# A change to a kernel

A Trainium2 kernel in raw Bass. Each change is traced through the code before it is run; then its result is given, and at the end why.

## The inputs

From the reference program:

~~~python
D_MODEL = 1024
BATCH = 1
SEQ = 256
DEPTH = 2
HEAD_DIM = 64
N_MIX_HEADS = D_MODEL // HEAD_DIM
A_Q_HEADS = N_MIX_HEADS // 2
A_KV_HEADS = 2
B_Q_HEADS = N_MIX_HEADS - A_Q_HEADS
B_KV_HEADS = 2
MIX_WIDTH = (A_Q_HEADS + B_Q_HEADS) * HEAD_DIM
QA_W = A_Q_HEADS * HEAD_DIM
KVA_W = A_KV_HEADS * HEAD_DIM
QB_W = B_Q_HEADS * HEAD_DIM
KVB_W = B_KV_HEADS * HEAD_DIM
IN_WIDTH = QA_W + 2 * KVA_W + QB_W + 2 * KVB_W
SPLITS = [QA_W, QA_W + KVA_W, QA_W + 2 * KVA_W, QA_W + 2 * KVA_W + QB_W,
          QA_W + 2 * KVA_W + QB_W + KVB_W]
BLOCK = 128
WINDOW = 128
GRID_W = 64
ROPE_THETA = 10000.0
ROPE_FREQS = HEAD_DIM // 4
PEER_HEADS = 8
PEER_NKEYS = 128
PEER_EXPERTS = PEER_NKEYS * PEER_NKEYS
PEER_DKEY = 256
PEER_TOPK = 16
PEER_CHUNK = 128
DEEPNORM_ALPHA = (2.0 * DEPTH) ** 0.25
DEEPNORM_BETA = (8.0 * DEPTH) ** -0.25
LN_EPS = 1e-5
RMS_EPS = 1e-6
NEG_INF = -1e30
DEPTH_2 = 1
MEM_LEN = 256
CONV_WIDTH = D_MODEL // 2
CONV_K = 3
ATT_HEADS = 8
KV_GROUPS = 2
def setup_inputs(seed=0):
    out = dict(first_inputs(seed))
    for name, value in second_inputs(seed + 1).items():
        if name != "x":
            out[name + "_2"] = value
    return out
def setup_inputs(seed=0):
    import zlib
    import numpy as np
    out = dict(_drawn_inputs(seed))
    spreads = {}
    factors = {'qn_g': 8.0,
     'kn_g': 7.188,
     'sink': 8.0,
     'gn_a_g': 3.714,
     'gn_b_g': 5.013,
     'pe_kc_2': 7.963}
    for name, (base, spread) in spreads.items():
        noise = np.random.default_rng([zlib.crc32(name.encode()), seed]).standard_normal(out[name].shape)
        drawn = base * np.exp(spread * noise) if base else spread * noise
        out[name] = __import__('jax').numpy.asarray(drawn.astype(out[name].dtype))
    for name, factor in factors.items():
        out[name] = (out[name] * factor).astype(out[name].dtype)
    return out
~~~

## The kernel

This version passes the check below. Parts that the changes do not touch are left out, as marked.

~~~python
import math
import numpy as np
import concourse.bass as bass
from concourse import mybir
from contextlib import ExitStack
P = 128
D = 1024
S = 256
DEPTH = 2
KB = D // P
TT = S // P
HD = 64
CW = 256
CHUNK = KB * CW
N_IN, N_O, N_WQ = 6, 4, 8
NK = 128
QW = CHUNK // 4
NPAIR = NK // 2
PH, TOPK = 8, 16
N_CONV, N_PROJ2 = 6, 6
P2W = 1304
NCMP = 15
# ... lines 23 to 28 left out
ARENA = NK * S
# ... lines 30 to 32 left out
def build(nc, A, out):
    F32, U32, I32, F32R = mybir.dt.float32, mybir.dt.uint32, mybir.dt.int32, mybir.dt.float32r
    ALU, ACT, AX = mybir.AluOpType, mybir.ActivationFunctionType, mybir.AxisListType
    MUL, ADD, SUB, MAX = ALU.mult, ALU.add, ALU.subtract, ALU.max
    ctx = ExitStack()
    with ctx:
        def sb(name, shape, dt=F32):
            return ctx.enter_context(nc.sbuf_tensor(name, shape, dt))
        def sem(name):
            return ctx.enter_context(nc.semaphore(name))
        arena = sb("arena", [P, ARENA])
# ... lines 44 to 54 left out
        ring = sb("ring", [P, 2, CHUNK])
        h = sb("h", [P, TT, D])
        wh = sb("wh", [P, 4, QW], F32R)
        wl = sb("wl", [P, 4, QW], F32R)
# ... lines 59 to 65 left out
        iota = sb("iota", [P, P])
        iota16 = sb("iota16", [P, TOPK])
# ... lines 68 to 77 left out
        qTc = region(28672, 2, S)
        scc = region(29184, 4, NK)
        scr = region(29696, 4, NK)
        s16 = region(30208, PH, 4 * TOPK)
        i16 = region(30720, PH, 4 * TOPK)
# ... lines 83 to 85 left out
        cand = peer_k[:, 0:2, :].rearrange("p t (i k) -> p t i k", i=1)[:, :, 0, :]
        candr = peer_k[:, 2:4, :].rearrange("p t (i k) -> p t i k", i=1)[:, :, 0, :]
        oneh = peer_k[:, 4:6, :].rearrange("p a b -> p (a b)").rearrange("p (a b) -> p a b", b=TOPK)
        t16 = sb("t16", [P, TT * TOPK])
        p16 = sb("p16", [P, TT * TOPK], U32)
        pj = sb("pj", [P, 2, TT * TOPK], U32)
        pf = sb("pf", [P, 2, TT * TOPK])
        sel = sb("sel", [P, 3, TT, PH * TOPK])
        selT = sb("selT", [P, 3, S])
# ... lines 95 to 101 stand in the diff
            return PS[:, 2 * s:2 * s + 2, :].rearrange("p a b -> p (a b)")
        acc = PS[:, 4:8, :].rearrange("p (t c) n -> p t (c n)", t=TT)
        chunk_in = [sem(f"chunk_in{s}") for s in (0, 1)]
        high_ready = [sem(f"high_ready{q}") for q in range(4)]
        parts_ready = [sem(f"parts_ready{q}") for q in range(4)]
        parts_free = [sem(f"parts_free{q}") for q in range(4)]
        xh_ready = [sem(f"xh_ready{s}") for s in (0, 1)]
        chunk_free = [sem(f"chunk_free{s}") for s in (0, 1)]
        act_full = [sem(f"act_full{s}") for s in (0, 1)]
        dve_full = [sem(f"dve_full{s}") for s in (0, 1)]
        slot_free = [sem(f"slot_free{s}") for s in (0, 1)]
# ... lines 113 to 124 left out
        sinkarg_ready, sinkexp_ready = sem("sinkarg_ready"), sem("sinkexp_ready")
        vals_ready = sem("vals_ready")
# ... lines 127 to 134 stand in the diff
        acc_ready = sem("acc_ready")
        h_ready = sem("h_ready")
# ... lines 137 to 148 left out
        dve_own, act_own, pool_own = sem("dve_own"), sem("act_own"), sem("pool_own")
# ... lines 150 to 199 left out
        qxT = region(4096, KB, S)
        kxT = region(6144, KB, S)
        vx = region(8192, TT, D)
# ... lines 203 to 206 left out
        def _(sp):
            def stream(src, n):
                with sp.Fori(0, n // 2) as i:
                    for s in (0, 1):
                        sp.wait_ge(chunk_free[s], 1)
                        sp.sem_inc(chunk_free[s], -1)
                        sp.dma_start(ring[:, s, :], src(2 * i + s)).then_inc(chunk_in[s], 16)
            def gain(at, *rows, block2=False):
                sp.wait_ge(gain_free[at], 1)
                sp.sem_inc(gain_free[at], -1)
                dst = (gains0, gains1, gains2)[at + block2 * at]
                for i, g in enumerate(rows):
                    sp.dma_start(dst[:, i, 0:g.shape[-1]],
                                 g.partition_broadcast(P)).then_inc(gain_in[2 * at + i], 16)
            for s in (0, 1):
                sp.sem_inc(chunk_free[s], 1)
            gain(0, A["ln_in_g"], A["ln_in_b"])
            with sp.Fori(0, DEPTH) as l:
# ... lines 225 to 227 left out
                sp.dma_start(ropeA[:, :, :, :], A["c_ropeA"]).then_inc(rope_in, 16)
                gain(1, A["gn_g"][l])
                sp.dma_start(biasB[:, :, :, :], A["c_biasB"]).then_inc(bias_in, 16)
                sp.wait_ge(keys_free, 1)
                sp.sem_inc(keys_free, -1)
                sp.dma_start(peer_k[:, :, :], A["peer_keys"][l]).then_inc(keys_in, 16)
# ... lines 234 to 241 left out
            gain(1, A["norm_mix_pre_2"], block2=True)
            stream(lambda c: A["w_in_2"][c], N_CONV + N_PROJ2)
            gain(0, A["norm_attn_out_2"])
            stream(lambda c: A["w1_2"][c], 8)
            gain(1, A["norm_mix_post_2"], block2=True)
            stream(lambda c: A["w_out_2"][c], 4)
            gain(0, A["norm_x_pre_2"])
            stream(lambda c: A["w_q_x_2"][c], 4)
            gain(1, A["norm_mem_2"], block2=True)
            stream(lambda c: A["w_kv_x_2"][c], 8)
            gain(0, A["norm_x_post_2"])
            stream(lambda c: A["w_o_x_2"][c], 4)
            gain(1, A["norm_ffn_pre_2"], block2=True)
            stream(lambda c: A["w_gate_up_2"][c], NFB)
            gain(0, A["norm_ffn_post_2"])
            stream(lambda c: A["w_down_2"][c], NFB // 2 - 1)
            sp.wait_ge(chunk_free[0], 1)
            sp.sem_inc(chunk_free[0], -1)
            sp.dma_start(ring[:, 0, :], A["w_down_2"][NFB // 2 - 1]).then_inc(chunk_in[0], 16)
# ... lines 261 to 265 left out
        def _(pool):
            def own(ins):
                ins.then_inc(pool_own, 1)
                pool.wait_ge(pool_own, 1)
                pool.sem_inc(pool_own, -1)
# ... lines 271 to 288 left out
            power(TT)
# ... lines 290 to 307 stand in the diff
                power(16)
                power(16)
                low_parts(N_O)
                power(TT)
                low_parts(N_WQ)
# ... lines 313 to 327 stand in the diff
            for i, (dst, src) in enumerate((
                    (causal[:, :, :], A["c_causal"]), (cmpbias[:, :, :], A["c_cmpbias"]),
                    (cmpmask[:, :, :], A["c_cmpmask"]), (hmask[:, :], A["c_hmask"]),
                    (peT[:, :, :], A["pe_2"]), (convw[:, :, :], A["conv_2"]),
                    (w2k[:, :, :, :], A["w2_2"]), (invf[:, :], A["c_invf"].partition_broadcast(P)))):
                pool.dma_start(dst, src).then_inc(consts_in[i], 16)
            pool.dma_start(pos_f[:, :].bitcast(I32), A["pos_2"]).then_inc(consts_in[8], 16)
# ... lines 335 to 341 left out
            pool.dma_start(memr[:, :, :], A["mem_2"][0].rearrange("(t p) d -> p t d", p=P)).then_inc(mem_in, 16)
# ... lines 343 to 352 left out
        def _(pe):
# ... lines 354 to 356 left out
            def transposes(s, full, pairs):
                pe.wait_ge(slot_free[s], 1)
                pe.sem_inc(slot_free[s], -1)
                for dst, src in pairs:
                    n = src.shape[0]
                    last = pe.transpose(dst, src, ident[0:n, 0:n])
                last.then_inc(full[s], 1)
            def to_xT(src):
# ... lines 365 to 370 left out
            def rows_by_chunk(s, full, width=CW):
                pe.wait_ge(slot_free[s], 1)
                pe.sem_inc(slot_free[s], -1)
                for q in range(4):
                    pe.wait_ge(parts_ready[q], 1)
                    pe.sem_inc(parts_ready[q], -1)
                    for t in range(TT):
                        for k in range(2):
                            for i, (x, w) in enumerate(((xh, wh), (xh, wl), (xl, wh))):
                                last = pe.matmul(PS[:, 2 * s + t, 0:width], x[:, 2 * q + k, t * P:(t + 1) * P],
# ... lines 381 to 385 left out
            def chunk_by_cols(s, full):
                pe.wait_ge(slot_free[s], 1)
                pe.sem_inc(slot_free[s], -1)
                for q in range(4):
                    pe.wait_ge(parts_ready[q], 1)
                    pe.sem_inc(parts_ready[q], -1)
                    for b in range(2):
                        for k in range(2):
                            for i, (w, x) in enumerate(((wh, xh), (wh, xl), (wl, xh))):
                                last = pe.matmul(PS[:, 2 * s + b, 0:S],
# ... lines 396 to 404 left out
            def attention(units, score, sums=None, value=None):
# ... lines 406 to 420 left out
                for u in range(units):
# ... lines 422 to 433 left out
                    for r in range(4):
                        for o, v in value(u, s, r):
                            for st in range(TT):
                                last = pe.matmul(o, prT[:, u % 2, 2 * r + st, :], v(st), start=st == 0,
# ... lines 438 to 441 left out
            with pe.Fori(0, DEPTH):
                to_xT(h)
                loop2(N_IN, rows_by_chunk, dve_full)
                for ab in (1, 0):
                    pe.wait_ge(src_ready, 1)
                    pe.sem_inc(src_ready, -1)
                    for t in range(TT):
                        src = proj[:, t, 768:1408] if ab else qkr[:, t, :]
# ... lines 450 to 465 left out
                with pe.Fori(0, N_WQ // 2) as i:
                    for s in (0, 1):
# ... lines 468 to 471 left out
                        for t in range(TT):
                            for p in range(2):
                                last = pe.matmul(PS[:, 2, (2 * t + p) * NK:(2 * t + p + 1) * NK],
                                                 qTc[:, p, t * P:(t + 1) * P],
                                                 peer_k[:, 2 * i + s, p * NK:(p + 1) * NK], start=True, stop=True)
                        last.then_inc(dve_full[1], 1)
                pe.wait_ge(keys_in, 16)
                pe.sem_inc(keys_in, -16)
                def experts():
                    for j in range(2):
                        pe.wait_ge(slot_free[j], 1)
                        pe.sem_inc(slot_free[j], -1)
                        for q in (2 * j, 2 * j + 1):
                            pe.wait_ge(parts_ready[q], 1)
                            pe.sem_inc(parts_ready[q], -1)
                            for k in range(4):
                                at = 4 * (q % 2) + k
                                for i, (w, x) in enumerate(((wh, xh), (wh, xl), (wl, xh))):
                                    last = pe.matmul(PS[:, 2 * j, 0:S], w[:, q, k * P:(k + 1) * P], x[:, at, :],
                                                     start=at + i == 0, stop=at + i == 9)
                            if q % 2 == 0:
                                last.then_inc(parts_free[q], 1)
                        last.then_inc(act_full[j], 1)
# ... lines 495 to 498 left out
                for t in range(TT):
                    transposes(t, dve_full, [(ps2(t)[:, i * P:(i + 1) * P], sel[:, i, t, :]) for i in range(3)])
                with pe.Fori(0, S // 8):
# ... lines 502 to 515 stand in the diff
                                  start=True, stop=False)
                def weigh(end=False):
                    for j in range(2):
                        pe.wait_ge(wst_ready[j], 1)
                        pe.sem_inc(wst_ready[j], -1)
                        for c in range(2):
                            q = 2 * j + c
                            pe.wait_ge(parts_ready[q], 1)
                            pe.sem_inc(parts_ready[q], -1)
                            for t in range(TT):
                                for i, (x, w) in enumerate(((0, wh), (0, wl), (1, wh))):
                                    last = pe.matmul(acc[:, t, c * 512:(c + 1) * 512],
                                                     wst[x][:, j, t * P:(t + 1) * P], w[:, q, :],
                                                     start=False, stop=end and j == 1 and i == 2)
                            if c == 0:
                                last.then_inc(parts_free[q], 1)
                        last.then_inc(wst_used[j], 1)
# ... lines 533 to 546 left out
            for kv in range(2):
# ... lines 548 to 551 left out
                for c in range(4):
# ... lines 553 to 555 left out
                    for hb in range(2):
                        for j in range(8):
                            last = pe.matmul(PS[:, 2 * kv + hb, 0:2 * NCMP],
# ... lines 559 to 573 left out
            for g in range(2):
                for hb in range(2):
                    last = pe.matmul(PS[0:NCMP, 0, g * HD:(g + 1) * HD], hidT[:, 0, hb, g * NCMP:(g + 1) * NCMP],
# ... lines 577 to 580 left out
            for hb in range(2):
                last = pe.matmul(PS[0:120, 2, 0:HD], hidx[:, hb, :], w2k[:, 1, hb, :], start=hb == 0, stop=hb == 1)
# ... lines 583 to 645 left out
            for c in range(NFB // 2):
# ... lines 647 to 649 left out
                for b in range(2):
                    for t in range(TT):
                        for q in range(2):
                            last = pe.matmul(acc[:, t, q * 512:(q + 1) * 512], ffT[:, 2 * c + b, t * P:(t + 1) * P],
                                             ring[:, s, b * D + q * 512:b * D + (q + 1) * 512],
                                             start=c + b == 0, stop=c + b == NFB // 2, skip_group_check=True)
                if c == NFB // 2 - 1:
                    last.then_inc(acc_ready, 1)
                else:
                    last.then_inc(chunk_free[s], 1)
        @block.scalar
        def _(act):
            def high(s, q):
# ... lines 663 to 667 left out
                act.activation(wh[:, q, :], ring[:, s, q * QW:(q + 1) * QW], ACT.Copy).then_inc(high_ready[q], 1)
            def high_parts(n, between=None, result=None):
                for q in range(4):
                    high(0, q)
                if between:
                    between()
                def chunk(c, s):
                    for q in range(3):
                        high(s, q)
                    if result:
                        result(c - 1, 1 - s)
                    high(s, 3)
                with act.Fori(0, n // 2 - 1) as i:
                    chunk(2 * i + 1, 1)
                    chunk(2 * i + 2, 0)
# ... lines 683 to 693 stand in the diff
                    act.wait_ge(act_full[t], 1)
                    act.sem_inc(act_full[t], -1)
                    act.activation(xh[:, k0:k0 + nk, t * P:(t + 1) * P],
                                   ps2(t)[:, 0:nk * P].rearrange("p (k n) -> p k n", k=nk),
                                   ACT.Copy).then_inc(xh_ready[t], 1)
            def halves(s):
                return PS[:, 2 * s:2 * s + 2, 0:CW]
# ... lines 701 to 720 left out
            act.dma_start(h[:, :, :], A["x"][0].rearrange("(t p) d -> p t d", p=P)).then_inc(x_in, 16)
            act.dma_start(qkg[:, :, :], A["qk_g"].partition_broadcast(P)).then_inc(consts_in[20], 16)
            act.dma_start(sinks[:, :, :], A["sink"].partition_broadcast(P)).then_inc(consts_in[21], 16)
            for q in range(4):
                act.sem_inc(parts_free[q], 1)
            with act.Fori(0, DEPTH):
                high_parts(N_IN, to_xT)
                for ab in (1, 0):
                    for t in range(TT):
                        evac(t, qkT[:, ab, 0:5, t * P:(t + 1) * P],
# ... lines 731 to 741 stand in the diff
                    high(s, 0)
# ... lines 743 to 758 left out
                experts(NPAIR - 1, 1)
                expert(NPAIR - 1, 1, 0)
                expert(NPAIR - 1, 1, 1)
                act.drain().then_inc(gelu_done, 1)
# ... lines 763 to 768 stand in the diff
                act.wait_ge(ang_ready, 1)
# ... lines 770 to 779 left out
            for kv in range(2):
                act.wait_ge(act_full[kv], 1)
                act.sem_inc(act_full[kv], -1)
                act.sem_inc(chunk_free[1], 1)
# ... lines 784 to 788 left out
            act.wait_ge(act_full[0], 1)
            act.sem_inc(act_full[0], -1)
            act.activation(kcT[0:HD, 0:NCMP], PS[0:HD, 0, 0:NCMP], ACT.Copy)
            act.activation(kcT[HD:P, NCMP:2 * NCMP], PS[HD:P, 0, 0:NCMP], ACT.Copy).then_inc(slot_free[0], 1)
# ... lines 793 to 795 left out
            evac(0, prT_c[0:120, :, :], PS[0:120, 0, 0:2 * P].rearrange("p (t n) -> p t n", t=TT))
            act.wait_ge(var2_ready, 1)
            act.sem_inc(var2_ready, -1)
# ... lines 799 to 813 stand in the diff
            high_parts(NFB, to_xT, silu)
        @block.vector
        def _(dve):
            def own(ins):
                ins.then_inc(dve_own, 1)
                dve.wait_ge(dve_own, 1)
                dve.sem_inc(dve_own, -1)
            def bc(ap, *shape):
                return ap.to_broadcast([P, *shape])
            def power(n, scale, eps, sums):
                dve.tensor_scalar(ve[:, 0:n], sums, scale, eps, MUL, ADD).then_inc(var_ready, 1)
                dve.wait_ge(rstd_ready, 1)
                dve.sem_inc(rstd_ready, -1)
            def layer_norm(src, dst, at):
# ... lines 828 to 837 left out
                dve.wait_ge(gain_in[2 * at], 16)
                dve.sem_inc(gain_in[2 * at], -16)
                dve.wait_ge(gain_in[2 * at + 1], 16)
                dve.sem_inc(gain_in[2 * at + 1], -16)
# ... lines 842 to 846 left out
                dve.sem_inc(gain_free[at], 1)
            def rms_norm(src, dst, at, width=D):
# ... lines 849 to 853 left out
                dve.wait_ge(gain_in[2 * at], 16)
                dve.sem_inc(gain_in[2 * at], -16)
# ... lines 856 to 859 left out
                dve.sem_inc(gain_free[at], 1)
            def residual_rms(src, at):
                rms_norm(src, tmp1, at)
                own(dve.tensor_tensor(h[:, :, :], h[:, :, :], tmp1[:, :, :], ADD))
            def take_rows(s):
# ... lines 865 to 870 stand in the diff
                    dve.sem_inc(xh_ready[t], -1)
                    dve.tensor_tensor(xl[:, k0:k0 + nk, t * P:(t + 1) * P],
                                      ps2(t)[:, 0:nk * P].rearrange("p (k n) -> p k n", k=nk),
                                      xh[:, k0:k0 + nk, t * P:(t + 1) * P].bitcast(F32), SUB
# ... lines 875 to 905 left out
            def shift(u, s, biased=None, scale=1.0, sink=None):
# ... lines 907 to 919 left out
                dve.tensor_tensor(shf[:, b, :, :], shf[:, b, :, :], bc(mx[:, b, :].unsqueeze(2), 4, S),
                                  SUB).then_inc(shifted_ready, 1)
                if sink is not None:
                    dve.tensor_tensor(snk[:, b, :], sink, mx[:, b, :], SUB).then_inc(sinkarg_ready, 1)
# ... lines 924 to 936 left out
            with dve.Fori(0, DEPTH) as l:
                dve.sem_inc(src_ready, 1)
                dve.sem_inc(arena_free, 1)
# ... lines 940 to 945 stand in the diff
                                        ).then_inc(slot_free[s], 1)
                own(dve.engine_nop())
# ... lines 948 to 969 left out
                for ab in range(2):
                    at = 640 if ab == 0 else 1408
# ... lines 972 to 1010 left out
                own(dve.tensor_tensor(o_all[:, :, :], o_all[:, :, :], bc(gains1[:, 0, :].unsqueeze(1), TT, D), MUL))
                dve.sem_inc(gain_free[1], 1)
                dve.sem_inc(src_ready, 1)
# ... lines 1014 to 1019 stand in the diff
                                                 PS[:, 2 * s:2 * s + 2, 0:CW], MUL,
                                                 ADD).then_inc(slot_free[s], 1)
                own(dve.engine_nop())
                layer_norm(h, h, 1)
                dve.sem_inc(src_ready, 1)
# ... lines 1025 to 1030 stand in the diff
                        dve.sem_inc(slot_free[1], 1)
                        for a in range(4):
                            dve.max(s16c[:, a, 0:8], scc[:, a, :])
                        own(dve.engine_nop())
# ... lines 1035 to 1040 left out
                        own(dve.engine_nop())
                        for a in range(4):
                            dve.max_index(i16c[:, a, 8:16], s16c[:, a, 8:16], scr[:, a, :])
                        own(dve.engine_nop())
# ... lines 1045 to 1084 stand in the diff
                own(dve.tensor_reduce(gsm[:, :], g3, AX.X, ADD))
                own(dve.reciprocal(gsm[:, :], gsm[:, :]))
                own(dve.tensor_tensor(g3, g3, bc(gsm[:, :].unsqueeze(2), TT * PH, TOPK), MUL))
                dve.sem_inc(src_ready, 1)
                for t in range(TT):
                    dve.wait_ge(dve_full[t], 1)
                    dve.sem_inc(dve_full[t], -1)
                    dve.tensor_copy(selT[:, :, t * P:(t + 1) * P],
                                    ps2(t)[:, 0:3 * P].rearrange("p (i n) -> p i n", i=3)).then_inc(slot_free[t], 1)
                own(dve.engine_nop())
# ... lines 1095 to 1150 stand in the diff
                for j in range(2):
                    stage(0, j)
                    low(0, 2 * j)
                    low(0, 2 * j + 1)
# ... lines 1155 to 1157 left out
                weights(NPAIR - 1, 1)
                for j in range(2):
# ... lines 1160 to 1165 stand in the diff
            dve.sem_inc(arena_free, 1)
# ... lines 1167 to 1196 left out
                dve.tensor_scalar(rope2[:, 1, :, c], a3[:, 6, :, :], 1.0 if half else -1.0, None, MUL)
# ... lines 1198 to 1212 stand in the diff
                                ).then_inc(slot_free[s], 1)
            own(dve.engine_nop())
# ... lines 1215 to 1302 left out
            for t, s in ((0, 1), (1, 0)):
# ... lines 1304 to 1308 left out
                dve.tensor_tensor(o_all[:, t, 0:512].rearrange("p (h d) -> p h d", d=HD),
                                  PS[:, 2 * s, :].rearrange("p (h d) -> p h d", d=HD),
                                  bc(dn_c[:, t, :].unsqueeze(2), 8, HD), MUL).then_inc(slot_free[s], 1)
# ... lines 1312 to 1336 left out
            attention(8, lambda u, s: shift(u, s, bc(causal[:, u % 2, :].unsqueeze(1), 4, S), SQ), finish2)
            rms_norm(o_all, o_all, 0, 512)
            dve.sem_inc(src_ready, 1)
            low_xT(4, 4)
# ... lines 1341 to 1346 stand in the diff
                                        ).then_inc(slot_free[s], 1)
                own(dve.engine_nop())
# ... lines 1349 to 1352 left out
            dve.sem_inc(src_ready, 1)
# ... lines 1354 to 1361 stand in the diff
                                  ps2(s).rearrange("p (r d) -> p r d", r=4),
                                  bc(den[:, t, :].unsqueeze(2), 4, S), MUL).then_inc(slot_free[s], 1)
# ... lines 1364 to 1371 left out
            low_xT()
# ... lines 1373 to 1378 stand in the diff
                                      MUL).then_inc(slot_free[s], 1)
                    own(dve.engine_nop())
# ... lines 1381 to 1464 left out
~~~

## The check

Each version is built for the chip and then run in the instruction-level simulator with its race detector on. The run must end, and the outputs must be finite and agree with the reference within bounds. A version can fail by a data race, a semaphore race, a deadlock, NaN or inf, wrong values, a read of memory that it has not written, or a refusal by the build. The simulator fills memory that was never written with NaN and refuses most reads of bytes that still belong to an earlier tile. The race detector takes semaphore waits and drains, with what follows from them, as order. Queue order serves between TensorE's matmuls and transposes, except in the row-tile case below; on another engine it does not order a compute instruction's write after an earlier compute instruction's read, whatever the distance. It also counts as data races, when nothing orders them, two engines on one PSUM bank and 32-partition quadrant, reads included; two matmuls from different row tiles of one tiling mode into one bank and quadrant; and two Pool instructions in which different Q7 cores both read or both write the same 16 partitions, the cores being counted from each operand's start partition. A wait on an engine's compute instruction covers its earlier compute instructions. Most reads of SBUF or PSUM bytes last written under another tensor's name are refused, padding included.

## Change 1, to the kernel above

~~~diff
--- before.py
+++ after.py
@@ -95,7 +95,7 @@
         gsm = sb("gsm", [P, TT * PH])
         ohA = gains0[:, 0, :].rearrange("p (s n k) -> p s n k", s=2, n=4)
         ohB = gains0[:, 1, :].rearrange("p (s n k) -> p s n k", s=2, n=4)
-        key2 = sb("key2", [P, 2, 4])
+        gst = sb("gst", [P, 4 * NK])
         wst = [m[:, 0:2, :] for m in (xh, xl)]
         PS = ctx.enter_context(nc.psum_tensor("PS", [P, 8, 512], F32))
         def ps2(s):
@@ -127,8 +127,9 @@
         evac_done = sem("evac_done")
         oneh_ready = sem("oneh_ready")
         choices_ready = sem("choices_ready")
-        key2_ready = [sem(f"key2_ready{s}") for s in (0, 1)]
-        key2_used = [sem(f"key2_used{s}") for s in (0, 1)]
+        gates_ready, gates_used = sem("gates_ready"), sem("gates_used")
+        oneh_used = sem("oneh_used")
+        gates_done = sem("gates_done")
         routing_done = sem("routing_done")
         wst_ready = [sem(f"wst_ready{s}") for s in (0, 1)]
         wst_used = [sem(f"wst_used{s}") for s in (0, 1)]
@@ -290,18 +291,11 @@
             def low_parts(n):
                 with pool.Fori(0, n // 2):
                     for s in (0, 1):
-                        for q in range(4):
+                        for q in range(3):
                             pool.wait_ge(high_ready[q], 1)
                             pool.sem_inc(high_ready[q], -1)
-                            low = pool.tensor_tensor(wl[:, q, :], ring[:, s, q * QW:(q + 1) * QW],
-                                                     wh[:, q, :].bitcast(F32), SUB)
-                            if q < 3:
-                                low.then_inc(parts_ready[q], 1)
-                        low.then_inc(pool_own, 1)
-                        pool.wait_ge(pool_own, 1)
-                        pool.sem_inc(pool_own, -1)
-                        pool.sem_inc(parts_ready[3], 1)
-                        pool.sem_inc(chunk_free[s], 1)
+                            pool.tensor_tensor(wl[:, q, :], ring[:, s, q * QW:(q + 1) * QW],
+                                               wh[:, q, :].bitcast(F32), SUB).then_inc(parts_ready[q], 1)
             with pool.Fori(0, DEPTH):
                 low_parts(N_IN)
                 power(20)
@@ -313,15 +307,13 @@
                 low_parts(NPAIR)
                 pool.wait_ge(choices_ready, 1)
                 pool.sem_inc(choices_ready, -1)
+                av = arena[:, :].rearrange("p (e n) -> p n e", n=S)
                 with pool.Fori(0, S // 8) as i:
-                    for s in (0, 1):
-                        pool.wait_ge(key2_used[s], 1)
-                        pool.sem_inc(key2_used[s], -1)
-                        own(pool.tensor_copy(key2[:, s, :], selT[:, 1, bass.ds(8 * i + 4 * s, 4)]))
-                        for n in range(4):
-                            last = pool.tensor_scalar(ohB[:, s, n, :], iota[:, :], key2[:, s, n:n + 1], None,
-                                                      ALU.is_equal)
-                        last.then_inc(key2_ready[s], 1)
+                    pool.wait_ge(gates_ready, 1)
+                    pool.sem_inc(gates_ready, -1)
+                    a = av[:, bass.ds(8 * i, 4), :]
+                    pool.tensor_tensor(a, a, gst[:, :].rearrange("p (n e) -> p n e", n=4),
+                                       MUL).then_inc(gates_used, 1)
                 power(TT)
             pool.wait_ge(arena_free2, 1)
             pool.sem_inc(arena_free2, -1)
@@ -502,14 +494,12 @@
                     for s in (0, 1):
                         pe.wait_ge(oneh_ready, 1)
                         pe.sem_inc(oneh_ready, -1)
-                        pe.wait_ge(key2_ready[s], 1)
-                        pe.sem_inc(key2_ready[s], -1)
                         pe.wait_ge(slot_free[s], 1)
                         pe.sem_inc(slot_free[s], -1)
                         for n in range(4):
                             last = pe.matmul(PS[:, 2 * s, n * P:(n + 1) * P], ohA[:, s, n, :], ohB[:, s, n, :],
                                              start=True, stop=True)
-                        last.then_inc(dve_full[s], 1)
+                        last.then_inc((act_full[0], dve_full[1])[s], 1)
                 for t in range(TT):
                     for c in range(2):
                         pe.matmul(acc[:, t, c * 512:(c + 1) * 512], identa[:, :], h[:, t, c * 512:(c + 1) * 512],
@@ -683,11 +673,12 @@
                 chunk(n - 1, 1)
                 if result:
                     result(n - 1, 1)
-            def evac(s, dst, src, parts=False):
+            def evac(s, dst, src, parts=None):
                 act.wait_ge(act_full[s], 1)
                 act.sem_inc(act_full[s], -1)
-                if parts:
+                if parts is not None:
                     act.sem_inc(parts_free[3], 1)
+                    act.sem_inc(chunk_free[parts], 1)
                 act.activation(dst, src, ACT.Copy).then_inc(slot_free[s], 1)
             def to_xT(nk=KB, k0=0):
                 for t in range(TT):
@@ -731,11 +722,13 @@
                              ps2(t)[:, 0:640].rearrange("p (k n) -> p k n", k=5))
                 attention(8, lambda u: SQ if u < 4 else 1.0, lambda u: u >= 4)
                 high_parts(N_O, to_xT)
-                high_parts(N_WQ, to_xT, lambda c, s: evac(0, qTc[:, :, :], halves(0), True))
+                high_parts(N_WQ, to_xT, lambda c, s: evac(0, qTc[:, :, :], halves(0), s))
                 def expert(c, s, j):
                     act.wait_ge(act_full[j], 1)
                     act.sem_inc(act_full[j], -1)
                     act.sem_inc(parts_free[2 * j + 1], 1)
+                    if j == 1:
+                        act.sem_inc(chunk_free[s], 1)
                     act.activation(arena[:, bass.ts(2 * c + j, S)], PS[:, 2 * j, 0:S],
                                    ACT.Gelu).then_inc(slot_free[j], 1)
                 def experts(c, s):
@@ -763,6 +756,21 @@
                 act.wait_ge(smarg_ready, 1)
                 act.sem_inc(smarg_ready, -1)
                 act.activation(sel[:, 2, :, :], sel[:, 2, :, :], ACT.Exp).then_inc(smexp_ready, 1)
+                act.sem_inc(gates_used, 1)
+                with act.Fori(0, S // 8):
+                    act.wait_ge(act_full[0], 1)
+                    act.sem_inc(act_full[0], -1)
+                    act.sem_inc(oneh_used, 1)
+                    act.wait_ge(gates_used, 1)
+                    act.sem_inc(gates_used, -1)
+                    act.activation(gst[:, :], PS[:, 0, :], ACT.Copy).then_inc(act_own, 1)
+                    act.wait_ge(act_own, 1)
+                    act.sem_inc(act_own, -1)
+                    act.sem_inc(gates_ready, 1)
+                    act.sem_inc(slot_free[0], 1)
+                act.wait_ge(gates_used, 1)
+                act.sem_inc(gates_used, -1)
+                act.sem_inc(gates_done, 1)
                 high_parts(NPAIR)
             def to_xT_and_trig():
                 to_xT()
@@ -799,15 +807,16 @@
             act.activation(ss[:, :], ss[:, :], ACT.Sqrt).then_inc(std2_ready, 1)
             attention(8, lambda u: 1.0)
             high_parts(4, lambda: to_xT(nk=4, k0=4))
-            high_parts(4, to_xT, lambda c, s: evac(s, qxT[:, bass.ds(2 * c, 2), :], halves(s), True))
-            high_parts(4, to_xT, lambda c, s: evac(s, kxT[:, bass.ds(2 * c, 2), :], halves(s), True))
-            high_parts(4, None, lambda c, s: evac(s, vx[:, :, bass.ds(CW * c, CW)], halves(s), True))
+            high_parts(4, to_xT, lambda c, s: evac(s, qxT[:, bass.ds(2 * c, 2), :], halves(s), s))
+            high_parts(4, to_xT, lambda c, s: evac(s, kxT[:, bass.ds(2 * c, 2), :], halves(s), s))
+            high_parts(4, None, lambda c, s: evac(s, vx[:, :, bass.ds(CW * c, CW)], halves(s), s))
             attention(TT, lambda u: 1.0 / 16)
             high_parts(4, to_xT)
             def silu(c, s):
                 act.wait_ge(act_full[s], 1)
                 act.sem_inc(act_full[s], -1)
                 act.sem_inc(parts_free[3], 1)
+                act.sem_inc(chunk_free[s], 1)
                 act.wait_ge(act_used, 1)
                 act.sem_inc(act_used, -1)
                 act.activation(sil[:, s, :], PS[:, 2 * s, 0:S], ACT.Silu).then_inc(silu_done, 1)
@@ -865,6 +874,16 @@
                 dve.wait_ge(dve_full[s], 1)
                 dve.sem_inc(dve_full[s], -1)
                 dve.sem_inc(parts_free[3], 1)
+                dve.sem_inc(chunk_free[s], 1)
+            def low(s, q):
+                dve.wait_ge(high_ready[q], 1)
+                dve.sem_inc(high_ready[q], -1)
+                dve.tensor_tensor(wl[:, q, :], ring[:, s, q * QW:(q + 1) * QW],
+                                  wh[:, q, :].bitcast(F32), SUB).then_inc(parts_ready[q], 1)
+            def low_parts(n):
+                with dve.Fori(0, n // 2):
+                    for s in (0, 1):
+                        low(s, 3)
             def low_xT(nk=KB, k0=0):
                 for t in range(TT):
                     dve.wait_ge(xh_ready[t], 1)
@@ -940,6 +959,7 @@
                 low_xT()
                 with dve.Fori(0, N_IN // 2) as i:
                     for s in (0, 1):
+                        low(s, 3)
                         take_rows(s)
                         dve.tensor_copy(proj[:, :, bass.ds(512 * i + 256 * s, 256)],
                                         PS[:, 2 * s:2 * s + 2, 0:CW]
@@ -1014,6 +1034,7 @@
                 low_xT()
                 with dve.Fori(0, N_O // 2) as i:
                     for s in (0, 1):
+                        low(s, 3)
                         take_rows(s)
                         c = bass.ds(512 * i + 256 * s, 256)
                         dve.scalar_tensor_tensor(h[:, :, c], h[:, :, c], ALPHA,
@@ -1025,6 +1046,7 @@
                 low_xT()
                 with dve.Fori(0, N_WQ // 2) as i:
                     for s in (0, 1):
+                        low(s, 3)
                         dve.wait_ge(dve_full[1], 1)
                         dve.sem_inc(dve_full[1], -1)
                         own(dve.tensor_copy(scc[:, :, :], PS[:, 2, :].rearrange("p (a n) -> p a n", a=4)))
@@ -1045,40 +1067,46 @@
                         c = 2 * i + s
                         dve.tensor_copy(s16[:, c, :], s16c[:, :, :].rearrange("p a k -> p (a k)"))
                         own(dve.tensor_copy(i16[:, c, :], i16c[:, :, :].rearrange("p a k -> p (a k)")))
-                with dve.Fori(0, PH) as c:
-                    sv = s16[:, c, :].rearrange("p (t a k) -> p t a k", t=TT, a=2)
-                    iv = i16[:, c, :].rearrange("p (t a k) -> p t a k", t=TT, a=2)
-                    for t in range(TT):
-                        dve.tensor_tensor(cand[:, t, :].rearrange("p (i j) -> p i j", i=TOPK),
-                                          bc(sv[:, t, 0, :].unsqueeze(2), TOPK, TOPK),
-                                          bc(sv[:, t, 1, :].unsqueeze(1), TOPK, TOPK), ADD)
-                    own(dve.engine_nop())
-                    for t in range(TT):
-                        k = TOPK * t
-                        own(dve.max(t16[:, k:k + 8], cand[:, t, :]))
-                        dve.max_index(p16[:, k:k + 8], t16[:, k:k + 8], cand[:, t, :])
-                        own(dve.match_replace(candr[:, t, :], t16[:, k:k + 8], cand[:, t, :], -3e38))
-                        own(dve.max(t16[:, k + 8:k + 16], candr[:, t, :]))
-                        own(dve.max_index(p16[:, k + 8:k + 16], t16[:, k + 8:k + 16], candr[:, t, :]))
-                    dve.tensor_scalar(pj[:, 0, :], p16[:, :], 4, None, ALU.logical_shift_right)
-                    own(dve.tensor_scalar(pj[:, 1, :], p16[:, :], 15, None, ALU.bitwise_and))
-                    own(dve.tensor_copy(pf[:, :, :], pj[:, :, :]))
-                    for a in range(2):
-                        own(dve.tensor_tensor(oneh[:, :, :], bc(iota16[:, :].unsqueeze(1), TT * TOPK, TOPK),
-                                              bc(pf[:, a, :].unsqueeze(2), TT * TOPK, TOPK), ALU.is_equal))
+                with dve.Fori(0, PH // 2) as cc:
+                    for u in (0, 3):
+                        c = 2 * cc + u // 3
+                        sv = s16[:, c, :].rearrange("p (t a k) -> p t a k", t=TT, a=2)
+                        iv = i16[:, c, :].rearrange("p (t a k) -> p t a k", t=TT, a=2)
                         for t in range(TT):
-                            x = oneh[:, TOPK * t:TOPK * t + TOPK, :]
-                            dve.tensor_tensor(x, x, bc(iv[:, t, a, :].unsqueeze(1), TOPK, TOPK), MUL)
+                            dve.tensor_tensor(cand[:, t, :].rearrange("p (i j) -> p i j", i=TOPK),
+                                              bc(sv[:, t, 0, :].unsqueeze(2), TOPK, TOPK),
+                                              bc(sv[:, t, 1, :].unsqueeze(1), TOPK, TOPK), ADD)
                         own(dve.engine_nop())
-                        own(dve.tensor_reduce(sel[:, a, :, bass.ts(c, TOPK)],
-                                              oneh[:, :, :].rearrange("p (t k) j -> p t k j", t=TT), AX.X, ADD))
-                    for t in range(TT):
-                        dve.tensor_scalar(sel[:, 2, t, bass.ts(c, TOPK)], t16[:, TOPK * t:TOPK * t + TOPK],
-                                          t16[:, TOPK * t:TOPK * t + 1], None, SUB)
-                    own(dve.engine_nop())
+                        low(u % 2, 3)
+                        for t in range(TT):
+                            k = TOPK * t
+                            own(dve.max(t16[:, k:k + 8], cand[:, t, :]))
+                            dve.max_index(p16[:, k:k + 8], t16[:, k:k + 8], cand[:, t, :])
+                            own(dve.match_replace(candr[:, t, :], t16[:, k:k + 8], cand[:, t, :], -3e38))
+                            own(dve.max(t16[:, k + 8:k + 16], candr[:, t, :]))
+                            own(dve.max_index(p16[:, k + 8:k + 16], t16[:, k + 8:k + 16], candr[:, t, :]))
+                        low((u + 1) % 2, 3)
+                        dve.tensor_scalar(pj[:, 0, :], p16[:, :], 4, None, ALU.logical_shift_right)
+                        own(dve.tensor_scalar(pj[:, 1, :], p16[:, :], 15, None, ALU.bitwise_and))
+                        own(dve.tensor_copy(pf[:, :, :], pj[:, :, :]))
+                        for a in range(2):
+                            own(dve.tensor_tensor(oneh[:, :, :], bc(iota16[:, :].unsqueeze(1), TT * TOPK, TOPK),
+                                                  bc(pf[:, a, :].unsqueeze(2), TT * TOPK, TOPK), ALU.is_equal))
+                            for t in range(TT):
+                                x = oneh[:, TOPK * t:TOPK * t + TOPK, :]
+                                dve.tensor_tensor(x, x, bc(iv[:, t, a, :].unsqueeze(1), TOPK, TOPK), MUL)
+                            own(dve.engine_nop())
+                            own(dve.tensor_reduce(sel[:, a, :, bass.ts(c, TOPK)],
+                                                  oneh[:, :, :].rearrange("p (t k) j -> p t k j", t=TT), AX.X, ADD))
+                        low((u + 2) % 2, 3)
+                        for t in range(TT):
+                            dve.tensor_scalar(sel[:, 2, t, bass.ts(c, TOPK)], t16[:, TOPK * t:TOPK * t + TOPK],
+                                              t16[:, TOPK * t:TOPK * t + 1], None, SUB)
+                        own(dve.engine_nop())
                 dve.sem_inc(keys_free, 1)
                 dve.sem_inc(routing_done, 1)
                 dve.sem_inc(smarg_ready, 1)
+                low_parts(NPAIR - 3 * PH)
                 dve.wait_ge(smexp_ready, 1)
                 dve.sem_inc(smexp_ready, -1)
                 g3 = sel[:, 2, :, :].rearrange("p t (h k) -> p (t h) k", h=PH)
@@ -1095,56 +1123,47 @@
                 dve.wait_ge(gelu_done, 1)
                 dve.sem_inc(gelu_done, -1)
                 dve.sem_inc(choices_ready, 1)
-                for s in (0, 1):
-                    dve.sem_inc(key2_used[s], 1)
                 av = arena[:, :].rearrange("p (e n) -> p n e", n=S)
                 def onehots(i, s):
                     for n in range(4):
                         at = 8 * i + 4 * s + n
-                        last = dve.tensor_scalar(ohA[:, s, n, :], iota[:, :], selT[:, 0, bass.ds(at, 1)],
-                                                 selT[:, 2, bass.ds(at, 1)], ALU.is_equal, MUL)
+                        dve.tensor_scalar(ohA[:, s, n, :], iota[:, :], selT[:, 0, bass.ds(at, 1)],
+                                          selT[:, 2, bass.ds(at, 1)], ALU.is_equal, MUL)
+                        last = dve.tensor_scalar(ohB[:, s, n, :], iota[:, :], selT[:, 1, bass.ds(at, 1)], None,
+                                                 ALU.is_equal)
                     last.then_inc(oneh_ready, 1)
-                def gate_in(i, s):
-                    dve.wait_ge(dve_full[s], 1)
-                    dve.sem_inc(dve_full[s], -1)
-                    dve.sem_inc(key2_used[s], 1)
-                    a = av[:, bass.ds(8 * i + 4 * s, 4), :]
-                    dve.tensor_tensor(a, a, PS[:, 2 * s, :].rearrange("p (n e) -> p n e", n=4),
-                                      MUL).then_inc(slot_free[s], 1)
+                def gate_in(i):
+                    dve.wait_ge(dve_full[1], 1)
+                    dve.sem_inc(dve_full[1], -1)
+                    a = av[:, bass.ds(8 * i + 4, 4), :]
+                    dve.tensor_tensor(a, a, PS[:, 2, :].rearrange("p (n e) -> p n e", n=4),
+                                      MUL).then_inc(slot_free[1], 1)
                 onehots(0, 0)
+                onehots(0, 1)
                 with dve.Fori(0, S // 8 - 1) as i:
-                    onehots(i, 1)
-                    gate_in(i, 0)
+                    dve.wait_ge(oneh_used, 1)
+                    dve.sem_inc(oneh_used, -1)
                     onehots(i + 1, 0)
-                    gate_in(i, 1)
-                onehots(S // 8 - 1, 1)
-                gate_in(S // 8 - 1, 0)
-                gate_in(S // 8 - 1, 1)
+                    gate_in(i)
+                    onehots(i + 1, 1)
+                gate_in(S // 8 - 1)
+                dve.wait_ge(oneh_used, 1)
+                dve.sem_inc(oneh_used, -1)
+                dve.wait_ge(gates_done, 1)
+                dve.sem_inc(gates_done, -1)
                 own(dve.engine_nop())
-                for s in (0, 1):
-                    dve.wait_ge(key2_used[s], 1)
-                    dve.sem_inc(key2_used[s], -1)
                 def stage(c, j):
                     w = arena[:, bass.ts(2 * c + j, S)]
                     own(dve.tensor_copy(wst[0][:, j, :], w))
                     dve.tensor_tensor(wst[1][:, j, :], w, wst[0][:, j, :].bitcast(F32),
                                       SUB).then_inc(wst_ready[j], 1)
-                def low(s, q):
-                    dve.wait_ge(high_ready[q], 1)
-                    dve.sem_inc(high_ready[q], -1)
-                    part = dve.tensor_tensor(wl[:, q, :], ring[:, s, q * QW:(q + 1) * QW],
-                                             wh[:, q, :].bitcast(F32), SUB)
-                    if q < 3:
-                        part.then_inc(parts_ready[q], 1)
-                    else:
-                        own(part)
-                        dve.sem_inc(parts_ready[3], 1)
-                        dve.sem_inc(chunk_free[s], 1)
                 def weights(c, s):
                     for j in range(2):
                         dve.wait_ge(wst_used[j], 1)
                         dve.sem_inc(wst_used[j], -1)
                         dve.sem_inc(parts_free[2 * j + 1], 1)
+                        if j == 1:
+                            dve.sem_inc(chunk_free[1 - s], 1)
                         stage(c, j)
                         low(s, 2 * j)
                         low(s, 2 * j + 1)
@@ -1160,6 +1179,7 @@
                     dve.wait_ge(wst_used[j], 1)
                     dve.sem_inc(wst_used[j], -1)
                     dve.sem_inc(parts_free[2 * j + 1], 1)
+                dve.sem_inc(chunk_free[1], 1)
                 dve.wait_ge(acc_ready, 1)
                 dve.sem_inc(acc_ready, -1)
                 layer_norm(acc, h, 0)
@@ -1198,15 +1218,18 @@
             own(dve.engine_nop())
             with dve.Fori(0, N_CONV // 2) as i:
                 for s in (0, 1):
+                    low(s, 3)
                     take_rows(s)
                     dve.tensor_copy(convT[:, bass.ds(4 * i + 2 * s, 2), :],
                                     PS[:, 2 * s:2 * s + 2, 0:S]).then_inc(slot_free[s], 1)
             with dve.Fori(0, (N_PROJ2 - 2) // 2) as i:
                 for s in (0, 1):
+                    low(s, 3)
                     take_rows(s)
                     dve.tensor_copy(proj2[:, :, bass.ds(512 * i + 256 * s, 256)],
                                     PS[:, 2 * s:2 * s + 2, 0:CW]).then_inc(slot_free[s], 1)
             for s, w in ((0, CW), (1, 24)):
+                low(s, 3)
                 take_rows(s)
                 dve.tensor_copy(proj2[:, :, 1024 + 256 * s:1024 + 256 * s + w],
                                 PS[:, 2 * s:2 * s + 2, 0:w]
@@ -1341,6 +1364,7 @@
             def rows_to(dst):
                 with dve.Fori(0, 2) as i:
                     for s in (0, 1):
+                        low(s, 3)
                         take_rows(s)
                         dve.tensor_copy(dst[:, :, bass.ds(512 * i + 256 * s, 256)],
                                         PS[:, 2 * s:2 * s + 2, 0:CW]
@@ -1354,8 +1378,10 @@
             low_xT()
             dve.wait_ge(mem_in, 16)
             rms_norm(memr, o_all, 1)
+            low_parts(4)
             dve.sem_inc(src_ready, 1)
             low_xT()
+            low_parts(8)
             def finish3(t, s):
                 own(dve.reciprocal(den[:, t, :], PS[:, 4 + t, 0:4]))
                 dve.tensor_tensor(o_all[:, t, :].rearrange("p (r d) -> p r d", r=4),
@@ -1373,6 +1399,7 @@
             dve.sem_inc(act_used, 2)
             with dve.Fori(0, NFB // 2) as i:
                 for s in (0, 1):
+                    low(s, 3)
                     dve.wait_ge(silu_done, 1)
                     dve.sem_inc(silu_done, -1)
                     dve.tensor_tensor(ffT[:, 2 * i + s, :], sil[:, s, :], PS[:, 2 * s + 1, 0:S],
~~~

### Trace

1. Hunks in order.
- `key2` [P,2,4] becomes `gst` [P,512] fp32.
- The four `key2_*` semaphores become `gates_ready`, `gates_used`, `oneh_used`, `gates_done`.
- Pool `low_parts`: q 0..2 only; its `chunk_free` increment is gone.
- Pool gate loop: multiplies half of `arena` by `gst`.
- PE: one wait removed; the s=0 gate matmuls signal `act_full[0]`.
- ACT `evac`, `expert`, `silu`: now increment `chunk_free`.
- ACT gate loop: bank 0 to `gst`.
- DVE: `take_rows` increments `chunk_free`; `low` moves up; a new `low_parts` does q=3.
- DVE: `low(s, 3)` is inserted in every consumer loop; routing is unrolled by two with three lows per head.
- DVE gate code: `ohB` added, `gate_in` for s=1 only; `weights` frees chunks; `low_parts(4)` and `low_parts(8)` in the cross-attention part.

2. Space and semaphores. `gst` takes 2048 bytes where `key2` took 32, so growth is 2016 bytes per partition. The total cannot be formed, as declarations are left out. Semaphores: 4 out, 4 in. For `gst`, ACT writes all 512 columns before `gates_ready`, so no unwritten read occurs.

3. Can a ring slot be refilled before its readers end? For the chunks split into parts, readers are ACT `high` (4 quarters), Pool low q 0..2 and DVE low q=3, with all four lows on DVE in the weights phase. Each low waits `high_ready[q]` and increments `parts_ready[q]`; PE waits all four before its last matmul, which raises `dve_full`, `act_full` or `wst_used`. `chunk_free` follows that wait in `take_rows`, `evac`, `expert` j=1, `silu` and `weights` j=1. The chain covers every one of these readers; closed by `pe.wait_ge(parts_ready[q], 1)`.

4. Is `chunk_free[s]` now raised by DVE and ACT in a racy way? A slot's next increment needs its chunk loaded, which needs SP's wait and decrement of the previous one. So one increment is outstanding at a time, and `sp.sem_inc(chunk_free[s], -1)` orders them.

5. Slots. `result(c - 1, 1 - s)` passes the consumed chunk's slot, and the final call passes `(n - 1, 1)`. `weights(c, s)` frees `1 - s` for chunk c-1, and after chunk 63 `chunk_free[1]` is raised. `expert(NPAIR - 1, 1, 1)` agrees, as 63 is odd. The expert calls inside `experts` are left out.

6. WAR on `wl[:, 3, :]`. DVE writes after `high_ready[3]`, which ACT raises after `parts_free[3]`, raised after the previous chunk's matmuls. For q 0..2 PE raises `parts_free`. The Pool-to-DVE turnover of `high_ready[0..2]` falls at the weights phase: Pool is then at `power(TT)`, which waits for the layer norm after the weights. No waiter competes.

7. N_IN trips. Chunk 0: ACT highs, DVE `low(0, 3)`, PE matmuls, `take_rows(0)` raises `parts_free[3]`. Chunk 1: ACT `high(1, 3)` passes, DVE `low(1, 3)`. Chunk 5 is the same. DVE needs nothing of chunk c+1 before releasing chunk c. In N_WQ, ACT's `evac` of chunk c-1 precedes `high(s, 3)` of c, and PE's key matmuls of c-1 precede its chunk c; no cycle.

8. Routing lows. Per `cc`: u=0 gives slots 0,1,0; u=3 gives 1,0,1. Four trips give 24 lows, then `low_parts(64 - 24)` gives 40 starting at slot 0; the sum is 64, matching Pool's `low_parts(NPAIR)`. Could `routing_done` be needed before chunk 23? The routing regions `s16` and `i16` begin at column 30208, which Gelu reaches at chunk 59, and `qTc` at 28672 is chunk 56. ACT's wait for `routing_done` is among left-out lines; only a wait before chunk 24 would block DVE, and the addresses call for none that early. `smarg_ready` is raised before the 40 lows, while ACT reaches it only after all experts; DVE waits `smexp_ready` after its lows. Closed as far as printed.

9. Gate loop, first trip. `slot_free` is 1 each after the `sel` transposes. DVE makes one-hots for s=0 and s=1; `oneh_ready` may stand at 2, both from DVE in order. PE s=0 writes bank 0 and raises `act_full[0]`; ACT raises `oneh_used`, takes the seeded `gates_used`, copies to `gst`, waits `act_own`, and raises `gates_ready` and `slot_free[0]`. Pool multiplies tokens 0..3 and raises `gates_used`. PE s=1 writes bank 2; DVE multiplies tokens 4..7. A middle trip i=15: tokens 120..123 by Pool, 124..127 by DVE. Last: 248..251 and 252..255; `onehots(31, 1)` reaches column 255.

10. Counts. `oneh_used`: 32 raised, 31+1 taken. `gate_in`: 31+1 for 32 PE raises. `gates_used`: 1+32 raised, 32+1 taken, so it returns to 0 for the second depth. The seed and Pool's first increment are separated by ACT's own decrement, through `gates_ready`.

11. One-hot overwrites. `onehots(i + 1, 0)` follows `oneh_used`, raised after s=0 matmuls complete; `onehots(i + 1, 1)` follows `gate_in(i)`, which waited `dve_full[1]`. Both `ohA` and `ohB` slots are free. The increment sits on the last DVE instruction, which covers its earlier ones.

12. PSUM and `arena` overlap. ACT reads bank 0 while PE writes or DVE reads bank 2; PE reuses bank 0 only after `slot_free[0]`. The Trainium skill's PSUM page bars GpSimd from PSUM, and Pool reads `gst` in SBUF, so the operand is legal. Pool and DVE touch disjoint 16-byte token groups in `arena`. Concurrent strided neighbours already occur where ACT writes `xh` for t=1 while DVE reads `xh` for t=0. Pool starts after `choices_ready`, raised after `gelu_done`. `stage` follows `gates_done`, which follows Pool's last `gates_used`, and DVE's own nop.

13. Consecutive Pool multiplies: the GPSIMD page warns that cores are not barriered, but each core keeps its own 16 partitions and the operands all start at partition 0.

14. Block 2 counts: conv 6, proj2 4+2, `rows_to` 4 twice, 4 and 8 in cross-attention, NFB. This matches the streams that need parts. `silu` frees the slot after `act_full[s]`; NFB alternates slots evenly.

15. Does `low_parts(4)` after `rms_norm(memr, o_all, 1)` deadlock? The norm waits `rstd_ready` from Pool. If Pool ran its q-chunk low parts before that `power`, PE would need q=3 from a blocked DVE. Pool's order there (lines 343 to 352) is left out; with the power first there is no cycle. `src_ready` raised later is harmless, since PE runs the q chunks before the memory transposes, and `low_parts(8)` follows `low_xT`.

16. Weights. Chunk c's slot is freed in `weights(c - 1)` at j=1, before `weights(c)` needs it; chunk 1 is already in slot 1. No cycle.

17. No printed line yields a fault. The riskiest new access is Pool's in-place multiply of `arena` beside DVE's, closed by the disjoint `bass.ds(8 * i, 4)` and `bass.ds(8 * i + 4, 4)` and by `gates_done`. The remaining risk is a deadlock from the unseen Pool order in step 15, then space. The forecast is a pass.

Verdict before the run: it passes the check (chance of passing: 72 in 100).

### Result

The version deadlocked.

~~~text
DeadlockException: Deadlock detected!
simulate(): machine quiescent with 5 timeline(s) still parked — deadlock:
  Core 0: PE waits for DVE, DVE waits for SP, SP waits for ACT, ACT waits for PE.
  The program has branches, so an instruction said to be still to come may never run.
  Core 0: PE is stuck at I-2863 (EventSemaphore, just before kernel.py:387): parts_ready3 (Sem109) is 0 and must be >= 1. DVE I-7061 (TensorTensor, kernel.py:881) would add 1, but comes 9 instructions after I-7047, where DVE is stuck; 7 more instructions would add to it.
  Core 0: DVE is stuck at I-7047 (EventSemaphore, just before kernel.py:866): gain_in2 (Sem129) is 0 and must be >= 16. SP I-362 (DMACopy, kernel.py:220) would add 16, but comes 9 instructions after I-341, where SP is stuck; 1 more instruction would add to it.
  Core 0: SP is stuck at I-341 (EventSemaphore, just before kernel.py:214): chunk_free0 (Sem116) is 0 and must be >= 1. ACT I-4592 (EventSemaphore, just before kernel.py:682) would add 1, but comes 2 instructions after I-4590, where ACT is stuck; 13 more instructions would add to it.
  Core 0: ACT is stuck at I-4590 (EventSemaphore, just before kernel.py:682): act_full0 (Sem118) is 0 and must be >= 1. PE I-2875 (Matmult, kernel.py:387) would add 1, but comes 12 instructions after I-2863, where PE is stuck; 8 more instructions would add to it.
  ... the rest is left out
~~~

## Trying a fix

DVE waits for `gain_in2` in `rms_norm(memr, o_all, 1)`; its next `low`, in the added `low_parts(4)`, would raise `parts_ready3` for PE. SP sends that gain, `norm_mem_2`, only after `stream(lambda c: A["w_q_x_2"][c], 4)`, where it waits for `chunk_free0`. ACT raises it in `evac` after `act_full0`, which needs PE's stuck matmuls. Two chunks fit `ring`, so the third cannot load. Before the change Pool made all four low parts, so DVE's wait held up nothing; moving quarter 3 closed the cycle. Fifth timeline: cut from the message. The gain must be requested before the query stream. Calling `low_parts(4)` ahead of the norm would likely block, since Pool's unseen `power` apparently precedes its low parts. No other printed stream has this inversion.

~~~diff
--- before.py
+++ after.py
@@ -248,6 +248,6 @@
             stream(lambda c: A["w_out_2"][c], 4)
             gain(0, A["norm_x_pre_2"])
+            gain(1, A["norm_mem_2"], block2=True)
             stream(lambda c: A["w_q_x_2"][c], 4)
-            gain(1, A["norm_mem_2"], block2=True)
             stream(lambda c: A["w_kv_x_2"][c], 8)
             gain(0, A["norm_x_post_2"])
~~~

The memory gain then needs only `gain_free[1]`, which the norm with `norm_mix_post_2` releases from weights already streamed, so DVE can reach its four low parts. The swap keeps every semaphore count, the order of gains and the space. SP now waits for that norm before loading query chunks; nothing printed makes the norm need them. A left-out dependency or a later fault hidden by this stop remains possible. Chance of passing: 85 in 100.

The patched version passed the check.

The pass confirms that requesting `norm_mem_2` earlier breaks the cycle; the patched version was not run on a chip. The patch cures the fault but over-orders. "The gain must be requested before the query stream" is false: before its third chunk is enough, as `ring` holds two. Given up is loading query chunks 0 and 1 ahead of `gain_free[1]`. The remark on Pool's order guesses at left-out lines.

## Why change 1 failed

Each engine passes the waits of its own stream in order, and a load queued behind a full two-slot ring is not issued until a slot is released. That comes from the code. Before the change Pool made the fourth quarter too, so DVE's wait for the gain held back no part of the query chunks. A chip would hang too (not run); the Trainium skill's hang page names unsatisfiable semaphore waits as a cause.

The trace in hindsight. Step 15 went wrong. It asked the right question, "Does `low_parts(4)` after `rms_norm(memr, o_all, 1)` deadlock?", but of the norm's waits it tested only `rstd_ready` from Pool and left out the gain load, so its "with the power first there is no cycle" is false. The printed body of `rms_norm` has `dve.wait_ge(gain_in[2 * at], 16)`.

Step 14 checked that the counts 4 and 8 match, which says nothing about where on DVE's queue the lows stand. Step 3 traced the chain from `parts_ready` to `chunk_free` for overwrites only, not for what SP queues behind that wait.

Step 17 named the Pool order as the remaining deadlock risk, but the reported cycle does not pass through Pool. Its "No printed line yields a fault" is false too, since the norm's wait, the SP queue and `low_parts(4)` are all printed. The patched version passes with the change's Pool and DVE lines untouched. Step 6's "For q 0..2 PE raises `parts_free`" is false for q 1 in the expert phases, where ACT raises it in `expert` and DVE in `weights`; the deadlock does not turn on it. The arithmetic of steps 2, 8 and 10 recounts correctly.

To carry over. When part of releasing a ring slot moves to another engine, list every wait that precedes the moved work on that engine, and check that nothing it waits for is queued on the loading engine behind a load that itself needs that slot's release. Here a gain load stood behind more chunks than the ring holds.
